# Gate projection with high and low weight halves packed in one stationary tile, and the stabiliser-row broadcast moved to split float32r operands

A Trainium2 kernel in raw Bass, reviewed for correctness before it was run.

## The reference

~~~python
import jax, jax.numpy as jnp
from jax import lax
import numpy as np
D_MODEL = 2048
BATCH = 1
SEQ = 256
DEPTH = 1
MLSTM_HEADS = 8
MLSTM_QK_DIM = D_MODEL // 16
MLSTM_V_DIM = D_MODEL // 8
MLSTM_QK_WIDTH = MLSTM_HEADS * MLSTM_QK_DIM
MLSTM_WIDTH = MLSTM_HEADS * MLSTM_V_DIM
CHUNK = 128
CONV_WIDTH = D_MODEL
CONV_K = 3
D_FF = ((8 * D_MODEL // 3 + 255) // 256) * 256
EPS = 1e-6
IN_SIZES = (MLSTM_QK_WIDTH, MLSTM_QK_WIDTH, MLSTM_WIDTH, MLSTM_WIDTH,
            MLSTM_HEADS, MLSTM_HEADS,
            CONV_WIDTH, CONV_WIDTH, CONV_WIDTH,
            D_MODEL, D_MODEL)
IN_WIDTH = sum(IN_SIZES)
kernel_name = "hybrid_mlstm_shortconv_gated_block"
def rmsnorm(x, g):
    xf = x.astype(jnp.float32)
    r = lax.rsqrt(jnp.mean(xf * xf, axis=-1, keepdims=True) + EPS)
    return (xf * r * g.astype(jnp.float32)).astype(x.dtype)
def split_columns(p):
    idx = []
    acc = 0
    for s in IN_SIZES[:-1]:
        acc += s
        idx.append(acc)
    return jnp.split(p, idx, axis=-1)
def mlstm_chunkwise(q, k, v, i_pre, f_pre):
    bsz, s_len, h, dk = q.shape
    dv = v.shape[-1]
    nc = s_len // CHUNK
    f32 = jnp.float32
    def to_chunks(t):
        return t.astype(f32).reshape(bsz, nc, CHUNK, h, -1).transpose(1, 0, 3, 2, 4)
    def gate_chunks(t):
        return t.astype(f32).reshape(bsz, nc, CHUNK, h).transpose(1, 0, 3, 2)
    log_f = jax.nn.log_sigmoid(f_pre.astype(f32))
    xs = (to_chunks(q), to_chunks(k), to_chunks(v), gate_chunks(i_pre), gate_chunks(log_f))
    causal = jnp.tril(jnp.ones((CHUNK, CHUNK), dtype=bool))
    def step(carry, inp):
        c_state, n_state, m_state = carry
        qc, kc, vc, li, lf = inp
        b = jnp.cumsum(lf, axis=-1)
        g = b[..., -1]
        dmat = b[..., :, None] - b[..., None, :] + li[..., None, :]
        dmat = jnp.where(causal, dmat, -jnp.inf)
        m_inter = b + m_state[..., None]
        m_comb = jnp.maximum(m_inter, jnp.max(dmat, axis=-1))
        w = jnp.exp(dmat - m_comb[..., None])
        scores = jnp.einsum('bhtk,bhsk->bhts', qc, kc) * w
        inter = jnp.exp(m_inter - m_comb)
        num = (jnp.einsum('bhts,bhsv->bhtv', scores, vc)
               + inter[..., None] * jnp.einsum('bhtk,bhkv->bhtv', qc, c_state))
        den = jnp.sum(scores, axis=-1) + inter * jnp.einsum('bhtk,bhk->bht', qc, n_state)
        h_out = num / jnp.maximum(jnp.abs(den), jnp.exp(-m_comb))[..., None]
        a = g[..., None] - b + li
        m_new = jnp.maximum(g + m_state, jnp.max(a, axis=-1))
        decay = jnp.exp(g + m_state - m_new)
        wk = jnp.exp(a - m_new[..., None])
        c_new = decay[..., None, None] * c_state + jnp.einsum('bhs,bhsk,bhsv->bhkv', wk, kc, vc)
        n_new = decay[..., None] * n_state + jnp.einsum('bhs,bhsk->bhk', wk, kc)
        return (c_new, n_new, m_new), h_out
    init = (jnp.zeros((bsz, h, dk, dv), f32), jnp.zeros((bsz, h, dk), f32), jnp.zeros((bsz, h), f32))
    _, hs = lax.scan(step, init, xs)
    return hs.transpose(1, 0, 3, 2, 4).reshape(bsz, s_len, h, dv)
def causal_depthwise_conv(u, w):
    s_len = u.shape[1]
    up = jnp.pad(u, ((0, 0), (CONV_K - 1, 0), (0, 0)))
    y = w[0] * up[:, 0:s_len]
    for j in range(1, CONV_K):
        y = y + w[j] * up[:, j:j + s_len]
    return y
def setup_inputs(seed: int = 0) -> dict:
    key = jax.random.key(seed)
    ks = jax.random.split(key, 16)
    f32 = jnp.float32
    nrm = lambda k, shape, scale: (jax.random.normal(k, shape, f32) * scale).astype(f32)
    x = jax.random.normal(ks[0], (BATCH, SEQ, D_MODEL), f32)
    norm_mix = 1.0 + nrm(ks[1], (DEPTH, D_MODEL), 0.02)
    w_in = nrm(ks[2], (DEPTH, D_MODEL, IN_WIDTH), D_MODEL ** -0.5)
    b_igate = nrm(ks[3], (DEPTH, MLSTM_HEADS), 0.1)
    b_fgate = (jnp.linspace(3.0, 6.0, MLSTM_HEADS, dtype=f32)[None, :]
               + nrm(ks[4], (DEPTH, MLSTM_HEADS), 0.1))
    conv_w = nrm(ks[5], (DEPTH, CONV_K, CONV_WIDTH), CONV_K ** -0.5)
    mh_norm = 1.0 + nrm(ks[6], (DEPTH, MLSTM_WIDTH), 0.02)
    w_branch_a = nrm(ks[7], (DEPTH, MLSTM_WIDTH, D_MODEL), MLSTM_WIDTH ** -0.5)
    w_branch_b = nrm(ks[8], (DEPTH, CONV_WIDTH, D_MODEL), CONV_WIDTH ** -0.5)
    w_out = nrm(ks[9], (DEPTH, D_MODEL, D_MODEL), D_MODEL ** -0.5)
    norm_ffn = 1.0 + nrm(ks[10], (DEPTH, D_MODEL), 0.02)
    w_gate = nrm(ks[11], (DEPTH, D_MODEL, D_FF), D_MODEL ** -0.5)
    w_up = nrm(ks[12], (DEPTH, D_MODEL, D_FF), D_MODEL ** -0.5)
    w_down = nrm(ks[13], (DEPTH, D_FF, D_MODEL), D_FF ** -0.5)
    norm_final = 1.0 + nrm(ks[14], (D_MODEL,), 0.02)
    return {"x": x, "norm_mix": norm_mix, "w_in": w_in, "b_igate": b_igate, "b_fgate": b_fgate,
            "conv_w": conv_w, "mh_norm": mh_norm, "w_branch_a": w_branch_a,
            "w_branch_b": w_branch_b, "w_out": w_out, "norm_ffn": norm_ffn,
            "w_gate": w_gate, "w_up": w_up, "w_down": w_down, "norm_final": norm_final}
def reference(x, norm_mix, w_in, b_igate, b_fgate, conv_w, mh_norm, w_branch_a,
              w_branch_b, w_out, norm_ffn, w_gate, w_up, w_down, norm_final):
    bsz, s_len, _ = x.shape
    for l in range(DEPTH):
        h = rmsnorm(x, norm_mix[l])
        proj = jnp.einsum('bsd,de->bse', h, w_in[l])
        q, k, v, o_pre, i_pre, f_pre, cb, cc, cx, ga, gb = split_columns(proj)
        q = q.reshape(bsz, s_len, MLSTM_HEADS, MLSTM_QK_DIM) * (MLSTM_QK_DIM ** -0.5)
        k = k.reshape(bsz, s_len, MLSTM_HEADS, MLSTM_QK_DIM)
        v = v.reshape(bsz, s_len, MLSTM_HEADS, MLSTM_V_DIM)
        hm = mlstm_chunkwise(q, k, v, i_pre + b_igate[l], f_pre + b_fgate[l])
        hm = hm * lax.rsqrt(jnp.mean(hm * hm, axis=-1, keepdims=True) + EPS)
        hm = hm.reshape(bsz, s_len, MLSTM_WIDTH) * mh_norm[l].astype(jnp.float32)
        hm = (jax.nn.sigmoid(o_pre.astype(jnp.float32)) * hm).astype(x.dtype)
        y_a = jnp.einsum('bse,ed->bsd', hm, w_branch_a[l])
        u = causal_depthwise_conv(cc * cx, conv_w[l])
        y_b = jnp.einsum('bse,ed->bsd', cb * u, w_branch_b[l])
        merged = jax.nn.sigmoid(ga) * y_a + jax.nn.sigmoid(gb) * y_b
        x = x + jnp.einsum('bsd,de->bse', merged, w_out[l])
        hf = rmsnorm(x, norm_ffn[l])
        act = jax.nn.silu(jnp.einsum('bsd,df->bsf', hf, w_gate[l])) * jnp.einsum('bsd,df->bsf', hf, w_up[l])
        x = x + jnp.einsum('bsf,fd->bsd', act, w_down[l])
    return rmsnorm(x, norm_final)
_drawn_inputs = setup_inputs
def setup_inputs(seed=0):
    import zlib
    import numpy as np
    out = dict(_drawn_inputs(seed))
    spreads = {}
    factors = {'b_igate': 64.0, 'mh_norm': 8.0, 'norm_ffn': 4.4, 'norm_final': 7.775}
    for name, (base, spread) in spreads.items():
        noise = np.random.default_rng([zlib.crc32(name.encode()), seed]).standard_normal(out[name].shape)
        drawn = base * np.exp(spread * noise) if base else spread * noise
        out[name] = __import__('jax').numpy.asarray(drawn.astype(out[name].dtype))
    for name, factor in factors.items():
        out[name] = (out[name] * factor).astype(out[name].dtype)
    return out
~~~

## The kernel before

This version passed the check below.

Parts that the change does not touch are left out, as marked.

~~~python
from contextlib import ExitStack
import numpy as np
import concourse.bass as bass
from concourse import mybir
ALU = mybir.AluOpType
ACT = mybir.ActivationFunctionType
AX = mybir.AxisListType
F32 = mybir.dt.float32
F32R = mybir.dt.float32r
P = 128
COLS = 512
RAW_SLOTS = 4
SPLIT_SLOTS = 2
KB = 4
MASKED = -1e30
def starts(turn):
    return isinstance(turn, int) and turn == 0
class Chunk:
    def __init__(self, at, turn=0, stride=0):
        self.at, self.turn, self.stride = at, turn, stride
    def count(self, more):
        return self.at + more + self.turn * self.stride
# ... lines 23 to 32 left out
def hybrid_block(nc, x, norm_mix, w_in, b_igate, b_fgate, conv_w, mh_norm, w_branch_a, w_branch_b,
                 w_out, norm_ffn, w_gate, w_up, w_down, norm_final, out):
    _, SEQ, D = x.shape
    H = b_igate.shape[1]
    DK, DV = D // 16, D // 8
    CHUNK = 128
    RT = SEQ // P
    KC = D // P
    F = w_gate.shape[2]
    FC = F // P
    NB = D // COLS
    FB = F // COLS
    TAPS = conv_w.shape[1]
    EPS = 1e-6
    QK_SCALE = float(DK) ** -0.5
    assert RT == 2 and CHUNK == P and DK == P and KC == 16 and NB == 4 and TAPS == 3
    C_QK, C_V, C_O = 0, 2 * H * DK, 2 * H * DK + H * DV
    C_GATES = C_O + H * DV
    C_CB = C_GATES + 2 * H
    C_CC, C_CX = C_CB + D, C_CB + 2 * D
    C_GA, C_GB = C_CB + 3 * D, C_CB + 4 * D
    BC = KC // KB
    G_QK = 0
    G_V = G_QK + 4 * BC
    G_CONV = G_V + 4 * BC
    G_O = G_CONV + 3 * NB * BC
    G_MERGE = G_O + NB * BC
    G_OUT = G_MERGE + 4 * NB * BC
    G_FFN = G_OUT + NB * BC
    G_DOWN = G_FFN + 2 * FB * BC
    G_END = G_DOWN + FC
    A_V, A_CONV = 4, 8
    A_O = A_CONV + 2 * NB
    A_MERGE = A_O + NB
    A_FFN = A_MERGE + 2 * NB
    V_MERGE = NB
    V_OUT = V_MERGE + 2 * NB
    V_FFN = V_OUT + NB
# ... lines 71 to 76 left out
    with ExitStack() as ctx:
        BASE = -(-nc.sbuf_base // 64) * 64
        CH = KB * COLS * 4
        AT = KC * SEQ * 4
        RING = BASE
# ... lines 82 to 84 left out
        Z = R3 + 2 * AT
# ... lines 86 to 88 left out
        w_hi = at("w_hi", [P, SPLIT_SLOTS, CH // 4], F32R, RING + RAW_SLOTS * CH)
        w_lo = at("w_lo", [P, SPLIT_SLOTS, CH // 4], F32R, RING + (RAW_SLOTS + SPLIT_SLOTS) * CH)
        xT_hi, xT_lo = at("xT_hi", [P, KC, SEQ], F32R, R1), at("xT_lo", [P, KC, SEQ], F32R, R1 + AT)
        cuT_hi, cuT_lo = at("cuT_hi", [P, KC, SEQ], F32R, R2), at("cuT_lo", [P, KC, SEQ], F32R, R2 + AT)
        hmT_hi, hmT_lo = at("hmT_hi", [P, KC, SEQ], F32R, R3), at("hmT_lo", [P, KC, SEQ], F32R, R3 + AT)
        xn = at("xn", [P, RT, D], F32, R2)
        GH = KC * P * 4
        wg_hi, wg_lo = at("wg_hi", [P, KC, P], F32R, R2 + AT), at("wg_lo", [P, KC, P], F32R, R2 + AT + GH)
        qk = at("qk", [P, RT, 2 * H * DK], F32, R3)
        s = R3 + RT * 2 * H * DK * 4
        head_qk = at("head_qk", [P, 2, 4, P], F32, s)
        head_qkT = at("head_qkT", [P, 2, 4, P], F32, s + 4096)
        head_w = at("head_w", [P, 2, RT, P], F32, s + 8192)
        head_sc = at("head_sc", [P, 2, RT, P], F32, s + 10240)
# ... lines 103 to 108 left out
        VX = RT * H * (DV + 1) * 4
# ... lines 110 to 112 left out
        wg_raw = at("wg_raw", [P, KC, 2 * H], F32, Z + 8192 + 512)
        s = Z + VX
        nat = at("nat", [P, RT, COLS], F32, s)
        pT = at("pT", [P, KB, SEQ + 32], F32, s + 4096)
        PAD = 32 - (TAPS - 1)
        diag = at("diag", [P, RT, P], F32, s)
        r_row = at("r_row", [64, SEQ], F32, s + 1024)
        ones_p = at("ones_p", [P, 64], F32, s + 2048)
        s += 4096 + KB * (SEQ + 32) * 4
        uT = at("uT", [P, KB, SEQ], F32, s)
        cbT = at("cbT", [P, KB, SEQ], F32, s + 4096)
        hm = at("hm", [P, RT, COLS], F32, s + 4096)
        s += 8192
        row = lambda name, k, n=RT: at(name, [H, n, P], F32, s + 1024 * k)
        r_a, r_lf, r_t, r_b, r_M, r_bM, r_negM = (row(n, k) for k, n in enumerate(
            ["r_a", "r_lf", "r_t", "r_b", "r_M", "r_bM", "r_negM"]))
        r_emc, r_wk, r_int = row("r_emc", 7), row("r_wk", 8, 1), at("r_int", [H, 1, P], F32, s + 8704)
        sel = [row("sel0", 0), row("sel1", 1)]
        s += 9216
        inter = at("inter", [P, DV + 1], F32, s)
        num = at("num", [P, DV + 1], F32, s + 1056)
        mT_hi, mT_lo = at("mT_hi", [P, KC, SEQ], F32R, Z), at("mT_lo", [P, KC, SEQ], F32R, Z + AT)
        gate = at("gate", [P, RT, COLS], F32, Z + 2 * AT)
        prod = at("prod", [P, RT, COLS], F32, Z + 2 * AT + 4096)
# ... lines 137 to 140 left out
        CONST = Z + 2 * AT + 12288
        assert s + 2 * 1056 <= CONST, (s, CONST)
        s = CONST
        ident = at("ident", [P, P], F32, s)
        causal = at("causal", [P, P], F32, s + 512)
        vecT = at("vecT", [P, 96], F32, s + 1024)
        ones = at("ones", [H, P], F32, s + 1408)
        cols = at("cols", [P, 6, H], F32, s + 1920)
        head_cols = at("head_cols", [P, 2, 6], F32, s + 2112)
        gate_bias = at("gate_bias", [H, 2], F32, s + 2176)
        half = at("half", [P, 2 * H], F32, s + 2208)
        ss = at("ss", [P, 2 * H], F32, s + 2272)
        rstd = at("rstd", [P, 2 * H], F32, s + 2336)
        ss1 = at("ss1", [P, RT, NB], F32, s + 2400)
        ssx = at("ssx", [P, 2, RT], F32, s + 2432)
        r_x = at("r_x", [P, 2, RT], F32, s + 2464)
        den = at("den", [P, 4], F32, s + 2496)
        sums = at("sums", [P, RT], F32, s + 2528)
        a_hi = at("a_hi", [P, 2, SEQ], F32R, CONST - 8192)
        a_lo = at("a_lo", [P, 2, SEQ], F32R, CONST - 8192 + 2048)
        assert s + 2560 <= nc.sbuf_usable_end, (s + 2560, nc.sbuf_usable_end)
        A_IN, WK, INT, EMC = 0, 2, 3, 4
        V_MIX, V_MH, V_FN, V_TAP = 0, KC, 2 * KC, 3 * KC
        ps = ctx.enter_context(nc.psum_tensor("ps", [P, 8, COLS], F32))
        def sem(name):
            return ctx.enter_context(nc.semaphore(name))
        raw_landed = [sem(f"raw_landed{n}") for n in range(RAW_SLOTS)]
# ... lines 168 to 173 left out
        x_again, final_landed, stored = sem("x_again"), sem("final_landed"), [sem("stored0"), sem("stored1")]
        setup, setup2 = sem("setup"), sem("setup2")
        x_squared, x_mean, x_rstd, diag_done = sem("x_squared"), sem("x_mean"), sem("x_rstd"), sem("diag_done")
        vec_turned, vec_ready = sem("vec_turned"), sem("vec_ready")
        x_turned, x_hi_done, x_lo_done = sem("x_turned"), sem("x_hi_done"), sem("x_lo_done")
        gw_hi, gw_lo, gates_done = sem("gw_hi"), sem("gw_lo"), sem("gates_done")
        rows_dve, rows_act, cols_turned, cols_ready = sem("rows_dve"), sem("rows_act"), sem("cols_turned"), sem("cols_ready")
        staged, turned, turned_out = sem("staged"), sem("turned"), sem("turned_out")
        selected, scored, weighed, exped, scores_done = (sem("selected"), sem("scored"), sem("weighed"),
                                                         sem("exped"), sem("scores_done"))
        kw_done, first_done, state_out, h0_done = sem("kw_done"), sem("first_done"), sem("state_out"), sem("h0_done")
        second_done, inter_out, h1_done, den_step = sem("second_done"), sem("inter_out"), sem("h1_done"), sem("den_step")
        cb_turned, cb_out = sem("cb_turned"), sem("cb_out")
# ... lines 187 to 198 left out
        GRP_HM, GRP_M, GRP_F = 0, NB, 2 * NB
        HI_HM, HI_M, HI_F = 0, NB * KB, NB * KB + NB
        @block.sync
        def _(sp):
# ... lines 203 to 213 left out
            def load_x(g):
                sp.dma_start(xn[:, :, g * COLS:(g + 1) * COLS],
                             x_rows[:, :, g * COLS:(g + 1) * COLS]).then_inc(x_landed[g], 16)
            sp.dma_start(vec_rows[V_MIX:V_MIX + KC, :], kp(norm_mix)).then_inc(small_landed[0], 16)
            load_x(0)
            sp.dma_start(vec_rows[V_MH:V_MH + KC, :], kp(mh_norm)).then_inc(small_landed[0], 16)
            sp.dma_start(vec_rows[V_FN:V_FN + KC, :], kp(norm_ffn)).then_inc(small_landed[0], 16)
            sp.dma_start(vec_rows[V_TAP:V_TAP + TAPS * KC, :],
                         conv_w.rearrange("o j (k p) -> (o j k) p", p=P)).then_inc(small_landed[0], 16)
            for q in range(BC):
# ... lines 224 to 230 left out
                if q + 1 < NB:
                    load_x(q + 1)
            sp.dma_start(wg_raw[:], w_in_k[:, :, C_GATES:C_GATES + 2 * H]).then_inc(small_landed[1], 16)
            sp.dma_start(gate_bias[:, 0:1], b_igate.rearrange("o h -> h o")).then_inc(small_landed[2], 16)
            sp.dma_start(gate_bias[:, 1:2], b_fgate.rearrange("o h -> h o")).then_inc(small_landed[2], 16)
            load_block(G_QK + BC, 0, 0, w_in_k, C_QK + COLS)
            for n in range(2, 4):
# ... lines 238 to 276 left out
        def _(pool):
            pool.memset(ident[:], 0.0).then_inc(setup, 1)
            pool.memset(causal[:], 0.0).then_inc(setup, 1)
            pool.wait_ge(setup, 2)
            pool.affine_select(out=ident[:], in_=ident[:], compare_op=ALU.not_equal, fill=1.0, base=0,
                               pattern=[[-1, P]], channel_multiplier=1).then_inc(setup, 1)
            pool.memset(half[:], -0.5).then_inc(setup, 1)
            pool.memset(ones[:], 1.0).then_inc(setup2, 1)
            pool.affine_select(out=causal[:], in_=causal[:], compare_op=ALU.is_ge, fill=MASKED, base=0,
                               pattern=[[1, P]], channel_multiplier=-1).then_inc(setup2, 1)
            pool.memset(ones_p[:], 1.0).then_inc(setup2, 1)
            pool.memset(wg_hi[:].bitcast(F32), 0.0).then_inc(setup2, 1)
            pool.memset(wg_lo[:].bitcast(F32), 0.0).then_inc(setup2, 1)
            def rstd_of(mean, source, total, result, squared, width, done):
                nc.gpsimd.tensor_scalar(out=total, in0=source, scalar1=1.0 / width, scalar2=EPS,
                                        op0=ALU.mult, op1=ALU.add).then_inc(mean, 1)
                pool.wait_ge(mean, squared)
                nc.gpsimd.tensor_tensor(out=result, in0=total, in1=half[:, 0:result.shape[1]],
                                        op=ALU.pow).then_inc(done, 1)
            pool.wait_ge(setup, 4)
            for r in range(RT):
                pool.wait_ge(x_squared, r + 1)
                rstd_of(x_mean, ssx[:, 0, r:r + 1], ssx[:, 1, r:r + 1], r_x[:, 0, r:r + 1], r + 1, D, x_rstd)
            pool.wait_ge(x_lo_done, KC)
            pool.wait_ge(gw_lo, 1)
            pool.memset(vx[:, :, :, DV:DV + 1], 1.0).then_inc(setup2, 1)
            pool.memset(pT[:, :, PAD:PAD + TAPS - 1], 0.0).then_inc(setup2, 1)
            qk_heads = qk[:].rearrange("p r (g n) -> p g r n", g=2)
            def stage(i):
                for b in range(2):
                    if not starts(i):
                        pool.wait_ge(h1_done, i * 2 + b - 1)
                    nc.gpsimd.tensor_copy(head_qk[:, b, :, :].rearrange("p (g r) n -> p g r n", g=2),
                                          qk_heads[:, :, :, bass.ds((i * 2 + b) * DK, DK)])
                    nc.gpsimd.tensor_copy(head_cols[:, b, :], cols[:, :, i * 2 + b]).then_inc(staged, 1)
            pool.wait_ge(act_out, A_V)
            pool.wait_ge(cols_ready, 1)
            stage(0)
            with pool.Fori(1, NB) as i:
                stage(i)
            pool.wait_ge(h_squared, RT * H)
            rstd_of(h_mean, ss[:], ss[:], rstd[:], 1, DV, h_rstd)
            pool.wait_ge(x1_summed, 1)
            rstd_of(x1_mean, sums[:], sums[:], r_x[:, 1, :], 1, D, x1_rstd)
            for r in range(RT):
                pool.wait_ge(y_total, r + 1)
                rstd_of(y_mean, sums[:, r:r + 1], ssx[:, 1, r:r + 1], r_x[:, 0, r:r + 1], r + 1, D, y_rstd)
        @block.scalar
        def _(act):
            copy = lambda o, i, **kw: nc.scalar.activation(o, i, ACT.Copy, **kw)
            def split(chunk):
                act.wait_ge(raw_landed[chunk.raw], chunk.landed())
                if not (isinstance(chunk.turn, int) and chunk.count(0) < SPLIT_SLOTS):
                    act.wait_ge(hi_used, chunk.count(1 - SPLIT_SLOTS))
                    act.wait_ge(lo_split, chunk.count(1 - SPLIT_SLOTS))
                copy(w_hi[:, chunk.split, :], w_raw[:, chunk.raw, :]).then_inc(hi_split, 1)
            def take(chunk, pair, dst, func=ACT.Copy):
                act.wait_ge(lo_used, chunk.count(1))
# ... lines 335 to 337 left out
            bank_kt = lambda b0: ps[:, b0:b0 + 2, :].rearrange("p b (k t) -> p (b k) t", k=2)
            def group_hi(n, dst, k0, step, scale_at=None):
                act.wait_ge(grp_turned, n)
                src = bank_kt(4)
                if scale_at is None:
                    copy(dst[:, bass.ds(k0, KB), :], src).then_inc(grp_hi, 1)
                    return
                for k in range(KB):
                    c = scale_at + k0 + k
                    copy(dst[:, k0 + k, :], src[:, k, :], scale=vecT[:, c:c + 1]).then_inc(grp_hi, 1)
            def x_high(g, ks=range(KB)):
                for k in ks:
# ... lines 350 to 354 left out
            act.wait_ge(vec_turned, 1)
            copy(vecT[:], ps[:, 2, 0:96]).then_inc(vec_ready, 1)
            act.wait_ge(vec_ready, 1)
            x_high(0, range(2))
            act.wait_ge(half_landed, 16)
            copy(w_hi[:, 0, 0:CH // 8], w_raw[:, 0, 0:CH // 8]).then_inc(half_hi, 1)
            x_high(0, range(2, KB))
            act.wait_ge(raw_landed[0], 16)
            copy(w_hi[:, 0, CH // 8:], w_raw[:, 0, CH // 8:]).then_inc(hi_split, 1)
            def qk_turn(i):
                for n in range(2):
# ... lines 366 to 369 left out
            for q in range(BC):
# ... lines 371 to 381 left out
                        act.wait_ge(x_squared, r)
                    nc.scalar.activation(sq_x[:], xn[:, r, :], ACT.Square,
                                         accum_out=ssx[:, 0, r:r + 1]).then_inc(x_squared, 1)
                if q == 3:
                    act.wait_ge(small_landed[1], 16)
                    act.wait_ge(setup2, 5)
                    copy(wg_hi[:, :, 0:64].rearrange("p k (g c) -> p k g c", g=2)[:, :, :, 0:H],
                         wg_raw[:].rearrange("p k (g c) -> p k g c", g=2)).then_inc(gw_hi, 1)
            act.wait_ge(x_rstd, RT)
            take(c, 0, qk[:, :, 0:COLS])
            for q in range(BC):
                c = Chunk(G_QK + BC + q)
                split(c.next())
            take(c, 1, qk[:, :, COLS:2 * COLS])
            with act.Fori(1, 2) as i:
                qk_turn(i)
            def gate_rows_1():
                act.wait_ge(rows_dve, 6)
                nc.scalar.activation(r_t[:], r_t[:], ACT.Exp).then_inc(rows_act, 1)
                act.wait_ge(rows_act, 1)
                nc.scalar.activation(r_t[:], r_t[:], ACT.Ln, bias=1.0).then_inc(rows_act, 1)
            def gate_rows_2():
                act.wait_ge(rows_dve, 15)
                nc.scalar.activation(r_wk[:, 0, :], r_a[:, 0, :], ACT.Exp, bias=r_negM[:, 0, P - 1:P])
                nc.scalar.activation(r_int[:, 0, :], r_negM[:, 1, :], ACT.Exp, bias=r_bM[:, 0, P - 1:P])
                nc.scalar.activation(r_emc[:], r_bM[:], ACT.Exp, scale=-1.0).then_inc(rows_act, 1)
            def v_turn(i):
                for n in range(2):
                    for q in range(BC):
                        c = Chunk(G_V + n * BC + q, i, 2 * BC)
                        split(c.next())
                        if starts(i) and n == 0 and q == 0:
                            act.wait_ge(setup2, 7)
                            gate_rows_1()
                        if starts(i) and n == 0 and q == 2:
# ... lines 417 to 426 left out
            def p_taken(d):
                act.wait_ge(p_turned, d + 1)
                if not starts(d):
                    act.wait_ge(cu_lo, d)
                copy(pT[:, :, 32:32 + SEQ], bank_kt(6)).then_inc(p_copied, 1)
                for k in range(KB):
                    last = copy(uT[:, k, :], bank_kt(6)[:, k, :],
                                scale=vecT[:, bass.ds(V_TAP + (TAPS - 1) * KC + k + d * KB, 1)])
                last.then_inc(p_read, 1)
            def cu_high(d):
                act.wait_ge(u_done, d + 1)
                copy(cuT_hi[:, bass.ds(d * KB, KB), :], uT[:]).then_inc(cu_hi, 1)
            def conv_turn(i):
                first = starts(i)
                def state(b):
                    act.wait_ge(first_done, i * 2 + b + 1)
                    copy(head_C[:, b, :], ps[:, 7, 0:DV + 1]).then_inc(state_out, 1)
                def carried(b):
                    act.wait_ge(second_done, i * 2 + b + 1)
                    if not (first and b == 0):
                        act.wait_ge(h1_done, i * 2 + b)
                    copy(inter[:], ps[:, 7, 0:DV + 1], scale=head_cols[:, b, INT:INT + 1]).then_inc(inter_out, 1)
                for j in range(3 * BC):
                    c = Chunk(G_CONV + j, i, 3 * BC)
# ... lines 451 to 453 left out
                    if j == 2:
# ... lines 455 to 457 left out
                        for b in range(2):
                            act.wait_ge(turned, i * 2 + b + 1)
                            copy(head_qkT[:, b, 0:2, :], ps[:, 6 + b, 0:2 * P], scale=QK_SCALE)
                            copy(head_qkT[:, b, 2:4, :], ps[:, 6 + b, 2 * P:4 * P]).then_inc(turned_out, 1)
                    if j == 3:
                        if not first:
# ... lines 464 to 471 left out
                    if j == 5:
                        act.wait_ge(cb_turned, i + 1)
                        if not first:
                            act.wait_ge(u_done, i)
                        copy(cbT[:], bank_kt(6)).then_inc(cb_out, 1)
                    if j == 6:
                        state(0)
# ... lines 479 to 590 left out
            for r in range(RT):
# ... lines 592 to 598 left out
                for n in range(NB // 2):
                    act.wait_ge(y_gained, r * (NB // 2) + n + 1)
                    part = y[:, r, (NB // 2 + n) * COLS:(NB // 2 + n + 1) * COLS]
                    copy(part, part, scale=r_x[:, 0, r:r + 1]).then_inc(y_right, 1)
        @block.vector
        def _(dve):
            V = nc.vector
            def split(chunk):
# ... lines 607 to 609 left out
                V.tensor_tensor(w_lo[:, chunk.split, :], w_raw[:, chunk.raw, :],
                                w_hi[:, chunk.split, :].bitcast(F32), ALU.subtract).then_inc(lo_split, 1)
            bank_kt = lambda b0: ps[:, b0:b0 + 2, :].rearrange("p b (k t) -> p (b k) t", k=2)
            def group_lo(n, steps, dst, hi, k0, scale_at=None):
                src = bank_kt(4)
                if scale_at is None:
                    dve.wait_ge(grp_hi, steps + 1)
                    V.tensor_tensor(dst[:, bass.ds(k0, KB), :], src, hi[:, bass.ds(k0, KB), :].bitcast(F32),
                                    ALU.subtract).then_inc(grp_lo, 1)
                    return
                for k in range(KB):
# ... lines 621 to 626 left out
            def x_low(g):
                for k in range(KB):
# ... lines 629 to 631 left out
                    V.scalar_tensor_tensor(
                        out=xT_lo[:, c, :], in0=bank_kt(4 + 2 * (g % 2))[:, k, :],
                        scalar=vecT[:, V_MIX + c:V_MIX + c + 1], in1=xT_hi[:, c, :].bitcast(F32),
                        op0=ALU.mult, op1=ALU.subtract).then_inc(x_lo_done, 1)
            x_low(0)
            split(Chunk(G_QK))
            for q in range(BC):
# ... lines 639 to 641 left out
                if q == 3:
                    dve.wait_ge(x_rstd, RT)
                    dve.wait_ge(setup, 3)
                    for r in range(RT):
                        V.tensor_scalar(out=diag[:, r, :], in0=ident[:], scalar1=r_x[:, 0, r:r + 1], scalar2=None,
                                        op0=ALU.mult).then_inc(diag_done, 1)
                    dve.wait_ge(gw_hi, 1)
                    V.tensor_tensor(wg_lo[:, :, 0:64].rearrange("p k (g c) -> p k g c", g=2)[:, :, :, 0:H],
                                    wg_raw[:].rearrange("p k (g c) -> p k g c", g=2),
                                    wg_hi[:, :, 0:64].rearrange("p k (g c) -> p k g c", g=2)[:, :, :, 0:H].bitcast(F32),
                                    ALU.subtract).then_inc(gw_lo, 1)
            with dve.Fori(1, 4) as i:
                for q in range(BC):
                    split(Chunk(G_QK + q, i, BC).next())
            def step(ins, n):
                ins.then_inc(rows_dve, 1)
                dve.wait_ge(rows_dve, n)
            def gate_rows_1():
                dve.wait_ge(gates_done, 1)
                dve.wait_ge(small_landed[2], 32)
                flat_row = lambda r: r[:].rearrange("h r t -> h (r t)")
                step(V.tensor_copy(r_row[:], ps[0:64, 7, 0:SEQ]), 1)
                V.tensor_tensor(flat_row(r_a), ps[0:H, 6, 0:SEQ], r_row[0:H, :], ALU.mult).then_inc(rows_dve, 1)
                step(V.tensor_tensor(flat_row(r_lf), ps[32:32 + H, 6, 0:SEQ], r_row[32:32 + H, :], ALU.mult), 3)
                V.tensor_scalar(out=r_a[:], in0=r_a[:], scalar1=gate_bias[:, 0:1], scalar2=None,
                                op0=ALU.add).then_inc(rows_dve, 1)
                step(V.tensor_scalar(out=r_lf[:], in0=r_lf[:], scalar1=gate_bias[:, 1:2], scalar2=None,
                                     op0=ALU.add), 5)
                V.scalar_tensor_tensor(out=r_t[:], in0=r_lf[:], scalar=-1.0, in1=r_lf[:], op0=ALU.mult,
                                       op1=ALU.min).then_inc(rows_dve, 1)
            def gate_rows_2():
                dve.wait_ge(rows_dve, 6)
                dve.wait_ge(rows_act, 2)
                step(V.scalar_tensor_tensor(out=r_lf[:], in0=r_lf[:], scalar=0.0, in1=r_t[:], op0=ALU.min,
                                            op1=ALU.subtract), 7)
                V.tensor_tensor_scan(r_b[:, 0, :], ones[:], r_lf[:, 0, :], 0.0, ALU.mult, ALU.add).then_inc(rows_dve, 1)
                step(V.tensor_tensor_scan(r_b[:, 1, :], ones[:], r_lf[:, 1, :], 0.0, ALU.mult, ALU.add), 9)
                step(V.tensor_tensor(r_a[:], r_a[:], r_b[:], ALU.subtract), 10)
                step(V.tensor_tensor_scan(r_M[:, 0, :], ones[:], r_a[:, 0, :], 0.0, ALU.mult, ALU.max), 11)
                step(V.tensor_tensor(r_bM[:, 0, :], r_M[:, 0, :], r_b[:, 0, :], ALU.add), 12)
                step(V.tensor_tensor_scan(r_M[:, 1, :], ones[:], r_a[:, 1, :], r_bM[:, 0, P - 1:P], ALU.mult,
                                          ALU.max), 13)
                V.tensor_tensor(r_bM[:, 1, :], r_M[:, 1, :], r_b[:, 1, :], ALU.add).then_inc(rows_dve, 1)
                V.tensor_scalar(out=r_negM[:], in0=r_M[:], scalar1=-1.0, scalar2=None,
                                op0=ALU.mult).then_inc(rows_dve, 1)
            for q in range(BC):
                split(Chunk(G_V + q).next())
                if q == 0:
                    dve.wait_ge(setup2, 7)
                    gate_rows_1()
                if q == 1:
                    gate_rows_2()
            with dve.Fori(1, 4) as i:
                for q in range(BC):
                    split(Chunk(G_V + q, i, BC).next())
            dve.wait_ge(cols_turned, 1)
            V.tensor_copy(cols[:].rearrange("p a h -> p (a h)"), ps[:, 7, 0:6 * H]).then_inc(cols_ready, 1)
            def tap(d, j):
                for k in range(KB):
# ... lines 701 to 705 left out
            def conv_low(d):
                dve.wait_ge(cu_hi, d + 1)
                V.tensor_tensor(cuT_lo[:, bass.ds(d * KB, KB), :], uT[:],
                                cuT_hi[:, bass.ds(d * KB, KB), :].bitcast(F32), ALU.subtract).then_inc(cu_lo, 1)
            def conv_0(d):
                dve.wait_ge(p_read, d + 1)
                tap(d, 1)
            def conv_1(d):
# ... lines 714 to 716 left out
                dve.wait_ge(cb_out, d + 1)
                V.tensor_tensor(uT[:], uT[:], cbT[:], ALU.mult).then_inc(u_done, 1)
            def conv_turn(i):
                first = starts(i)
                def normalise(b, source, emc, dst, steps, done):
                    d = source[:, DV:DV + 1]
                    V.tensor_scalar(out=den[:, 0:1], in0=d, scalar1=head_cols[:, b, emc:emc + 1], scalar2=None,
                                    op0=ALU.max).then_inc(den_step, 1)
                    dve.wait_ge(den_step, steps + 1)
                    V.scalar_tensor_tensor(out=den[:, 1:2], in0=d, scalar=-1.0, in1=den[:, 0:1], op0=ALU.mult,
                                           op1=ALU.max).then_inc(den_step, 1)
                    dve.wait_ge(den_step, steps + 2)
                    V.reciprocal(den[:, 2:3], den[:, 1:2]).then_inc(den_step, 1)
                    dve.wait_ge(den_step, steps + 3)
                    V.tensor_scalar(out=dst, in0=source[:, 0:DV], scalar1=den[:, 2:3], scalar2=None,
                                    op0=ALU.mult).then_inc(done, 1)
                STEPS = 7
                def h_first(b):
# ... lines 735 to 737 left out
                def h_second(b):
                    dve.wait_ge(inter_out, i * 2 + b + 1)
                    V.tensor_tensor(num[:], ps[:, 6, 0:DV + 1], inter[:], ALU.add).then_inc(den_step, 1)
                    dve.wait_ge(den_step, i * (2 * STEPS) + b * STEPS + 4)
                    normalise(b, num[:], EMC + 1, vx[:, 1, i * 2 + b, 0:DV],
                              i * (2 * STEPS) + b * STEPS + 4, h1_done)
                for j in range(3 * BC):
# ... lines 745 to 747 left out
                        conv_0(i - 1)
                    if j == 1:
                        if not first:
                            dve.wait_ge(scored, i * 2)
                        else:
                            dve.wait_ge(cols_turned, 1)
                        for b in range(2):
                            V.tensor_scalar(out=sel[b][:], in0=r_negM[:], scalar1=ident[0:H, bass.ds(i * 2 + b, 1)],
                                            scalar2=None, op0=ALU.mult).then_inc(selected, 1)
                        if not first:
                            conv_1(i - 1)
                    if j == 2 and not first:
                        conv_low(i - 1)
                    if j == 3:
                        for b in range(2):
                            dve.wait_ge(scored, i * 2 + b + 1)
                            V.tensor_tensor(head_w[:, b, :, :], ps[:, 6 + b, 2 * P:4 * P].rearrange("p (r t) -> p r t", r=RT),
                                            causal[:].rearrange("p (o t) -> p o t", o=1).to_broadcast([P, RT, P]),
                                            ALU.add).then_inc(weighed, 1)
                        for b in range(2):
                            dve.wait_ge(exped, i * 2 + b + 1)
                            if not first:
                                dve.wait_ge(second_done, i * 2)
                            V.tensor_tensor(head_sc[:, b, :, :], ps[:, 6 + b, 0:2 * P].rearrange("p (r t) -> p r t", r=RT),
                                            head_w[:, b, :, :], ALU.mult).then_inc(scores_done, 1)
                    if j == 4:
                        for b in range(2):
                            dve.wait_ge(staged, i * 2 + b + 1)
                            V.tensor_scalar(out=head_kw[:, b, :], in0=head_qk[:, b, 2, :],
                                            scalar1=head_cols[:, b, WK:WK + 1], scalar2=None,
                                            op0=ALU.mult).then_inc(kw_done, 1)
                    if j == 6:
                        h_first(0)
# ... lines 781 to 815 left out
            def merge_turn(i):
                first = starts(i)
                for j in range(4 * BC):
# ... lines 819 to 825 left out
                    if j == 3 + BC:
                        dve.wait_ge(lo_used, c.count(1))
                        dve.wait_ge(act_out, A_MERGE + 1 + i * 2)
                        V.tensor_tensor(prod[:], ps[:, 2:4, :], gate[:], ALU.mult).then_inc(dve_out, 1)
                dve.wait_ge(lo_used, c.count(1))
                dve.wait_ge(act_out, A_MERGE + 2 + i * 2)
# ... lines 832 to 896 left out
            for r in range(RT):
# ... lines 898 to 902 left out
                for n in range(NB):
                    dve.wait_ge(down_done, r * NB + n + 1)
                    V.tensor_tensor(block_of(x1, n), ps[:, 4 * r + n, :], block_of(x1, n), ALU.add).then_inc(y_sum, 1)
                dve.wait_ge(y_sum, (r + 1) * NB)
                gained(0)
                dve.wait_ge(y_squared, (r + 1) * NB)
                V.tensor_reduce(sums[:, r:r + 1], ss1[:, r, :], axis=AX.X, op=ALU.add).then_inc(y_total, 1)
                gained(1)
                dve.wait_ge(y_rstd, r + 1)
                for n in range(NB // 2):
                    V.scalar_tensor_tensor(out=block_of(y, n), in0=block_of(x1, n), scalar=r_x[:, 0, r:r + 1],
                                           in1=g_final[:, n * COLS:(n + 1) * COLS], op0=ALU.mult,
                                           op1=ALU.mult).then_inc(y_left, 1)
        @block.tensor
        def _(pe):
            T = nc.tensor
            def project(chunk, banks, hi, lo, q, midway=None):
                rows = lambda part, k, r: part[:, q * KB + k, r * P:(r + 1) * P]
                first = isinstance(chunk.turn, int) and chunk.count(0) == G_QK
# ... lines 922 to 940 left out
                last.then_inc(lo_used, 1)
            def turn_block(source, bank, done, each_bank=False):
                for k in range(KB):
                    for r in range(RT):
# ... lines 945 to 959 left out
            pe.wait_ge(small_landed[0], 64)
            T.transpose(ps[:, 2, 0:96], vec_rows[:], ident[0:96, 0:96]).then_inc(vec_turned, 1)
            turn_x(0)
            warm(12)
# ... lines 964 to 973 left out
                    for q in range(BC):
                        project(Chunk(at_chunk + n * BC + q, i, 2 * BC), 2 * n, xT_hi, xT_lo, q)
            with pe.Fori(1, 2) as i:
                two_blocks(G_QK, i, 0)
            pe.wait_ge(gw_lo, 1)
            for k in range(KC):
                T.matmul(ps[:, 6, 0:SEQ], wg_hi[:, k, :], xT_hi[:, k, :], start=(k == 0), stop=False)
                T.matmul(ps[:, 6, 0:SEQ], wg_hi[:, k, :], xT_lo[:, k, :], start=False, stop=False)
                last = T.matmul(ps[:, 6, 0:SEQ], wg_lo[:, k, :], xT_hi[:, k, :], start=False, stop=(k == KC - 1))
            pe.wait_ge(diag_done, RT)
            pe.wait_ge(setup2, 3)
            for r in range(RT):
                last = T.matmul(ps[0:64, 7, r * P:(r + 1) * P], ones_p[:], diag[:, r, :], start=True, stop=True)
            last.then_inc(gates_done, 1)
            with pe.Fori(0, 2) as i:
                two_blocks(G_V, i, A_V)
            pe.wait_ge(rows_act, 3)
            for n, r in enumerate((r_a[:, 0, :], r_a[:, 1, :], r_wk[:, 0, :], r_int[:, 0, :], r_emc[:, 0, :],
                                   r_emc[:, 1, :])):
                last = T.matmul(ps[:, 7, n * H:(n + 1) * H], r, ident[0:H, 0:H], start=True, stop=True)
            last.then_inc(cols_turned, 1)
            def conv_turn(i):
# ... lines 996 to 1001 left out
                def head_scores(b):
                    pe.wait_ge(turned_out, i * 2 + b + 1)
                    pe.wait_ge(selected, i * 2 + b + 1)
                    for r in range(RT):
                        T.matmul(ps[:, 6 + b, r * P:(r + 1) * P], head_qkT[:, b, 2 + r, :], head_qkT[:, b, r, :],
                                 start=True, stop=True)
                    T.matmul(ps[:, 6 + b, 2 * P:4 * P], ones[:], sel[b][:], start=True, stop=True).then_inc(scored, 1)
                def head_first(b):
                    pe.wait_ge(scores_done, i * 2 + b + 1)
                    pe.wait_ge(kw_done, i * 2 + b + 1)
                    v = vx[:, 0, i * 2 + b, :]
                    T.matmul(ps[:, 6, 0:DV + 1], head_sc[:, b, 0, :], v, start=True, stop=True)
                    T.matmul(ps[:, 7, 0:DV + 1], head_kw[:, b, :], v, start=True, stop=True).then_inc(first_done, 1)
                def head_second(b):
                    pe.wait_ge(state_out, i * 2 + b + 1)
                    pe.wait_ge(h0_done, i * 2 + b + 1)
                    T.matmul(ps[:, 6, 0:DV + 1], head_sc[:, b, 1, :], vx[:, 1, i * 2 + b, :], start=True, stop=True)
                    T.matmul(ps[:, 7, 0:DV + 1], head_qkT[:, b, 1, :], head_C[:, b, :], start=True,
                             stop=True).then_inc(second_done, 1)
                for j in range(3 * BC):
                    if j == 0:
# ... lines 1023 to 1163 left out
            ALL = range(NB)
# ... lines 1165 to 1212 left out
_INS = ["x", "norm_mix", "w_in", "b_igate", "b_fgate", "conv_w", "mh_norm", "w_branch_a", "w_branch_b",
        "w_out", "norm_ffn", "w_gate", "w_up", "w_down", "norm_final"]
def kernel(**inputs):
# ... lines 1216 to 1219 left out
    for name in _INS:
        a = np.ascontiguousarray(inputs[name])
        arrays[f"in_{name}"] = a
        args.append(nc.dram_tensor(f"in_{name}", a.shape, mybir.dt.from_np(a.dtype), kind="ExternalInput").ap())
    out = nc.dram_tensor("out_y", inputs["x"].shape, F32, kind="ExternalOutput").ap()
# ... lines 1225 to 1228 left out
~~~

## The change

The gate weights' high and low float32r parts now share one 128-column tile, `wg`, so the gate projection takes two matmuls per K block instead of three. VectorE then adds the two row groups. The per-head broadcast of `r_negM` also leaves fp32: its high and low parts sit on partitions 0–7 and 32–39 of `neg`, a selector `pick` chooses both rows of a head, and a single float32r matmul against `ones` sums and broadcasts them. The aim is less TensorE time at practically unchanged precision.

~~~diff
--- before.py
+++ after.py
@@ -91,10 +91,9 @@
         xT_hi, xT_lo = at("xT_hi", [P, KC, SEQ], F32R, R1), at("xT_lo", [P, KC, SEQ], F32R, R1 + AT)
         cuT_hi, cuT_lo = at("cuT_hi", [P, KC, SEQ], F32R, R2), at("cuT_lo", [P, KC, SEQ], F32R, R2 + AT)
         hmT_hi, hmT_lo = at("hmT_hi", [P, KC, SEQ], F32R, R3), at("hmT_lo", [P, KC, SEQ], F32R, R3 + AT)
         xn = at("xn", [P, RT, D], F32, R2)
-        GH = KC * P * 4
-        wg_hi, wg_lo = at("wg_hi", [P, KC, P], F32R, R2 + AT), at("wg_lo", [P, KC, P], F32R, R2 + AT + GH)
+        wg = at("wg", [P, KC, P], F32R, R2 + AT)
         qk = at("qk", [P, RT, 2 * H * DK], F32, R3)
         s = R3 + RT * 2 * H * DK * 4
         head_qk = at("head_qk", [P, 2, 4, P], F32, s)
         head_qkT = at("head_qkT", [P, 2, 4, P], F32, s + 4096)
@@ -115,10 +114,10 @@
         nat = at("nat", [P, RT, COLS], F32, s)
         pT = at("pT", [P, KB, SEQ + 32], F32, s + 4096)
         PAD = 32 - (TAPS - 1)
         diag = at("diag", [P, RT, P], F32, s)
-        r_row = at("r_row", [64, SEQ], F32, s + 1024)
-        ones_p = at("ones_p", [P, 64], F32, s + 2048)
+        r_row = at("r_row", [P, SEQ], F32, s + 1024)
+        ones_p = at("ones_p", [P, P], F32, s + 2048)
         s += 4096 + KB * (SEQ + 32) * 4
         uT = at("uT", [P, KB, SEQ], F32, s)
         cbT = at("cbT", [P, KB, SEQ], F32, s + 4096)
         hm = at("hm", [P, RT, COLS], F32, s + 4096)
@@ -126,9 +125,10 @@
         row = lambda name, k, n=RT: at(name, [H, n, P], F32, s + 1024 * k)
         r_a, r_lf, r_t, r_b, r_M, r_bM, r_negM = (row(n, k) for k, n in enumerate(
             ["r_a", "r_lf", "r_t", "r_b", "r_M", "r_bM", "r_negM"]))
         r_emc, r_wk, r_int = row("r_emc", 7), row("r_wk", 8, 1), at("r_int", [H, 1, P], F32, s + 8704)
-        sel = [row("sel0", 0), row("sel1", 1)]
+        neg = at("neg", [64, RT, P], F32R, s + 1024 * 2)
+        sel = [at(f"sel{b}", [64, RT, P], F32R, s + 1024 * b) for b in range(2)]
         s += 9216
         inter = at("inter", [P, DV + 1], F32, s)
         num = at("num", [P, DV + 1], F32, s + 1056)
         mT_hi, mT_lo = at("mT_hi", [P, KC, SEQ], F32R, Z), at("mT_lo", [P, KC, SEQ], F32R, Z + AT)
@@ -143,9 +143,9 @@
         s = CONST
         ident = at("ident", [P, P], F32, s)
         causal = at("causal", [P, P], F32, s + 512)
         vecT = at("vecT", [P, 96], F32, s + 1024)
-        ones = at("ones", [H, P], F32, s + 1408)
+        ones = at("ones", [64, P], F32R, s + 1408)
         cols = at("cols", [P, 6, H], F32, s + 1920)
         head_cols = at("head_cols", [P, 2, 6], F32, s + 2112)
         gate_bias = at("gate_bias", [H, 2], F32, s + 2176)
         half = at("half", [P, 2 * H], F32, s + 2208)
@@ -157,9 +157,10 @@
         den = at("den", [P, 4], F32, s + 2496)
         sums = at("sums", [P, RT], F32, s + 2528)
         a_hi = at("a_hi", [P, 2, SEQ], F32R, CONST - 8192)
         a_lo = at("a_lo", [P, 2, SEQ], F32R, CONST - 8192 + 2048)
-        assert s + 2560 <= nc.sbuf_usable_end, (s + 2560, nc.sbuf_usable_end)
+        pick = at("pick", [64, H], F32, s + 2560)
+        assert s + 2592 <= nc.sbuf_usable_end, (s + 2592, nc.sbuf_usable_end)
         A_IN, WK, INT, EMC = 0, 2, 3, 4
         V_MIX, V_MH, V_FN, V_TAP = 0, KC, 2 * KC, 3 * KC
         ps = ctx.enter_context(nc.psum_tensor("ps", [P, 8, COLS], F32))
         def sem(name):
@@ -176,8 +177,9 @@
         x_squared, x_mean, x_rstd, diag_done = sem("x_squared"), sem("x_mean"), sem("x_rstd"), sem("diag_done")
         vec_turned, vec_ready = sem("vec_turned"), sem("vec_ready")
         x_turned, x_hi_done, x_lo_done = sem("x_turned"), sem("x_hi_done"), sem("x_lo_done")
         gw_hi, gw_lo, gates_done = sem("gw_hi"), sem("gw_lo"), sem("gates_done")
+        neg_hi, neg_lo = sem("neg_hi"), sem("neg_lo")
         rows_dve, rows_act, cols_turned, cols_ready = sem("rows_dve"), sem("rows_act"), sem("cols_turned"), sem("cols_ready")
         staged, turned, turned_out = sem("staged"), sem("turned"), sem("turned_out")
         selected, scored, weighed, exped, scores_done = (sem("selected"), sem("scored"), sem("weighed"),
                                                          sem("exped"), sem("scores_done"))
@@ -280,14 +282,14 @@
             pool.wait_ge(setup, 2)
             pool.affine_select(out=ident[:], in_=ident[:], compare_op=ALU.not_equal, fill=1.0, base=0,
                                pattern=[[-1, P]], channel_multiplier=1).then_inc(setup, 1)
             pool.memset(half[:], -0.5).then_inc(setup, 1)
-            pool.memset(ones[:], 1.0).then_inc(setup2, 1)
+            pool.memset(ones[:].bitcast(F32), 1.0).then_inc(setup2, 1)
             pool.affine_select(out=causal[:], in_=causal[:], compare_op=ALU.is_ge, fill=MASKED, base=0,
                                pattern=[[1, P]], channel_multiplier=-1).then_inc(setup2, 1)
             pool.memset(ones_p[:], 1.0).then_inc(setup2, 1)
-            pool.memset(wg_hi[:].bitcast(F32), 0.0).then_inc(setup2, 1)
-            pool.memset(wg_lo[:].bitcast(F32), 0.0).then_inc(setup2, 1)
+            pool.memset(wg[:].bitcast(F32), 0.0).then_inc(setup2, 1)
+            pool.memset(neg[:].bitcast(F32), 0.0).then_inc(setup2, 1)
             def rstd_of(mean, source, total, result, squared, width, done):
                 nc.gpsimd.tensor_scalar(out=total, in0=source, scalar1=1.0 / width, scalar2=EPS,
                                         op0=ALU.mult, op1=ALU.add).then_inc(mean, 1)
                 pool.wait_ge(mean, squared)
@@ -384,9 +386,9 @@
                                          accum_out=ssx[:, 0, r:r + 1]).then_inc(x_squared, 1)
                 if q == 3:
                     act.wait_ge(small_landed[1], 16)
                     act.wait_ge(setup2, 5)
-                    copy(wg_hi[:, :, 0:64].rearrange("p k (g c) -> p k g c", g=2)[:, :, :, 0:H],
+                    copy(wg[:, :, 0:64].rearrange("p k (g c) -> p k g c", g=2)[:, :, :, 0:H],
                          wg_raw[:].rearrange("p k (g c) -> p k g c", g=2)).then_inc(gw_hi, 1)
             act.wait_ge(x_rstd, RT)
             take(c, 0, qk[:, :, 0:COLS])
             for q in range(BC):
@@ -395,17 +397,18 @@
             take(c, 1, qk[:, :, COLS:2 * COLS])
             with act.Fori(1, 2) as i:
                 qk_turn(i)
             def gate_rows_1():
-                act.wait_ge(rows_dve, 6)
+                act.wait_ge(rows_dve, 8)
                 nc.scalar.activation(r_t[:], r_t[:], ACT.Exp).then_inc(rows_act, 1)
                 act.wait_ge(rows_act, 1)
                 nc.scalar.activation(r_t[:], r_t[:], ACT.Ln, bias=1.0).then_inc(rows_act, 1)
             def gate_rows_2():
-                act.wait_ge(rows_dve, 15)
+                act.wait_ge(rows_dve, 17)
                 nc.scalar.activation(r_wk[:, 0, :], r_a[:, 0, :], ACT.Exp, bias=r_negM[:, 0, P - 1:P])
                 nc.scalar.activation(r_int[:, 0, :], r_negM[:, 1, :], ACT.Exp, bias=r_bM[:, 0, P - 1:P])
                 nc.scalar.activation(r_emc[:], r_bM[:], ACT.Exp, scale=-1.0).then_inc(rows_act, 1)
+                copy(neg[0:H, :, :], r_negM[:]).then_inc(neg_hi, 1)
             def v_turn(i):
                 for n in range(2):
                     for q in range(BC):
                         c = Chunk(G_V + n * BC + q, i, 2 * BC)
@@ -645,11 +648,10 @@
                     for r in range(RT):
                         V.tensor_scalar(out=diag[:, r, :], in0=ident[:], scalar1=r_x[:, 0, r:r + 1], scalar2=None,
                                         op0=ALU.mult).then_inc(diag_done, 1)
                     dve.wait_ge(gw_hi, 1)
-                    V.tensor_tensor(wg_lo[:, :, 0:64].rearrange("p k (g c) -> p k g c", g=2)[:, :, :, 0:H],
-                                    wg_raw[:].rearrange("p k (g c) -> p k g c", g=2),
-                                    wg_hi[:, :, 0:64].rearrange("p k (g c) -> p k g c", g=2)[:, :, :, 0:H].bitcast(F32),
+                    part = lambda c: wg[:, :, c:c + 64].rearrange("p k (g c) -> p k g c", g=2)[:, :, :, 0:H]
+                    V.tensor_tensor(part(64), wg_raw[:].rearrange("p k (g c) -> p k g c", g=2), part(0).bitcast(F32),
                                     ALU.subtract).then_inc(gw_lo, 1)
             with dve.Fori(1, 4) as i:
                 for q in range(BC):
                     split(Chunk(G_QK + q, i, BC).next())
@@ -659,29 +661,32 @@
             def gate_rows_1():
                 dve.wait_ge(gates_done, 1)
                 dve.wait_ge(small_landed[2], 32)
                 flat_row = lambda r: r[:].rearrange("h r t -> h (r t)")
-                step(V.tensor_copy(r_row[:], ps[0:64, 7, 0:SEQ]), 1)
-                V.tensor_tensor(flat_row(r_a), ps[0:H, 6, 0:SEQ], r_row[0:H, :], ALU.mult).then_inc(rows_dve, 1)
-                step(V.tensor_tensor(flat_row(r_lf), ps[32:32 + H, 6, 0:SEQ], r_row[32:32 + H, :], ALU.mult), 3)
-                V.tensor_scalar(out=r_a[:], in0=r_a[:], scalar1=gate_bias[:, 0:1], scalar2=None,
-                                op0=ALU.add).then_inc(rows_dve, 1)
-                step(V.tensor_scalar(out=r_lf[:], in0=r_lf[:], scalar1=gate_bias[:, 1:2], scalar2=None,
-                                     op0=ALU.add), 5)
+                step(V.tensor_copy(r_row[:], ps[:, 7, 0:SEQ]), 1)
+                for n, (at_row, r) in enumerate(((0, r_a), (32, r_lf), (64, r_t), (96, r_b))):
+                    V.tensor_tensor(flat_row(r), ps[at_row:at_row + H, 6, 0:SEQ], r_row[at_row:at_row + H, :],
+                                    ALU.mult).then_inc(rows_dve, 1)
+                dve.wait_ge(rows_dve, 5)
+                V.scalar_tensor_tensor(out=r_a[:], in0=r_a[:], scalar=gate_bias[:, 0:1], in1=r_t[:], op0=ALU.add,
+                                       op1=ALU.add).then_inc(rows_dve, 1)
+                step(V.scalar_tensor_tensor(out=r_lf[:], in0=r_lf[:], scalar=gate_bias[:, 1:2], in1=r_b[:],
+                                            op0=ALU.add, op1=ALU.add), 7)
                 V.scalar_tensor_tensor(out=r_t[:], in0=r_lf[:], scalar=-1.0, in1=r_lf[:], op0=ALU.mult,
                                        op1=ALU.min).then_inc(rows_dve, 1)
             def gate_rows_2():
-                dve.wait_ge(rows_dve, 6)
+                dve.wait_ge(rows_dve, 8)
                 dve.wait_ge(rows_act, 2)
                 step(V.scalar_tensor_tensor(out=r_lf[:], in0=r_lf[:], scalar=0.0, in1=r_t[:], op0=ALU.min,
-                                            op1=ALU.subtract), 7)
-                V.tensor_tensor_scan(r_b[:, 0, :], ones[:], r_lf[:, 0, :], 0.0, ALU.mult, ALU.add).then_inc(rows_dve, 1)
-                step(V.tensor_tensor_scan(r_b[:, 1, :], ones[:], r_lf[:, 1, :], 0.0, ALU.mult, ALU.add), 9)
-                step(V.tensor_tensor(r_a[:], r_a[:], r_b[:], ALU.subtract), 10)
-                step(V.tensor_tensor_scan(r_M[:, 0, :], ones[:], r_a[:, 0, :], 0.0, ALU.mult, ALU.max), 11)
-                step(V.tensor_tensor(r_bM[:, 0, :], r_M[:, 0, :], r_b[:, 0, :], ALU.add), 12)
-                step(V.tensor_tensor_scan(r_M[:, 1, :], ones[:], r_a[:, 1, :], r_bM[:, 0, P - 1:P], ALU.mult,
-                                          ALU.max), 13)
+                                            op1=ALU.subtract), 9)
+                V.tensor_tensor_scan(r_b[:, 0, :], ones[0:H, :].bitcast(F32), r_lf[:, 0, :], 0.0, ALU.mult,
+                                     ALU.add).then_inc(rows_dve, 1)
+                step(V.tensor_tensor_scan(r_b[:, 1, :], ones[0:H, :].bitcast(F32), r_lf[:, 1, :], 0.0, ALU.mult, ALU.add), 11)
+                step(V.tensor_tensor(r_a[:], r_a[:], r_b[:], ALU.subtract), 12)
+                step(V.tensor_tensor_scan(r_M[:, 0, :], ones[0:H, :].bitcast(F32), r_a[:, 0, :], 0.0, ALU.mult, ALU.max), 13)
+                step(V.tensor_tensor(r_bM[:, 0, :], r_M[:, 0, :], r_b[:, 0, :], ALU.add), 14)
+                step(V.tensor_tensor_scan(r_M[:, 1, :], ones[0:H, :].bitcast(F32), r_a[:, 1, :], r_bM[:, 0, P - 1:P], ALU.mult,
+                                          ALU.max), 15)
                 V.tensor_tensor(r_bM[:, 1, :], r_M[:, 1, :], r_b[:, 1, :], ALU.add).then_inc(rows_dve, 1)
                 V.tensor_scalar(out=r_negM[:], in0=r_M[:], scalar1=-1.0, scalar2=None,
                                 op0=ALU.mult).then_inc(rows_dve, 1)
             for q in range(BC):
@@ -690,8 +695,13 @@
                     dve.wait_ge(setup2, 7)
                     gate_rows_1()
                 if q == 1:
                     gate_rows_2()
+                if q == 3:
+                    dve.wait_ge(neg_hi, 1)
+                    V.tensor_tensor(neg[32:32 + H, :, :], r_negM[:], neg[0:H, :, :].bitcast(F32),
+                                    ALU.subtract).then_inc(neg_lo, 1)
+                    V.tensor_tensor(pick[:], ident[0:64, 0:H], ident[0:64, 32:32 + H], ALU.add).then_inc(neg_lo, 1)
             with dve.Fori(1, 4) as i:
                 for q in range(BC):
                     split(Chunk(G_V + q, i, BC).next())
             dve.wait_ge(cols_turned, 1)
@@ -750,10 +760,11 @@
                         if not first:
                             dve.wait_ge(scored, i * 2)
                         else:
                             dve.wait_ge(cols_turned, 1)
+                            dve.wait_ge(neg_lo, 2)
                         for b in range(2):
-                            V.tensor_scalar(out=sel[b][:], in0=r_negM[:], scalar1=ident[0:H, bass.ds(i * 2 + b, 1)],
+                            V.tensor_scalar(out=sel[b][:], in0=neg[:].bitcast(F32), scalar1=pick[:, bass.ds(i * 2 + b, 1)],
                                             scalar2=None, op0=ALU.mult).then_inc(selected, 1)
                         if not first:
                             conv_1(i - 1)
                     if j == 2 and not first:
@@ -976,15 +987,14 @@
             with pe.Fori(1, 2) as i:
                 two_blocks(G_QK, i, 0)
             pe.wait_ge(gw_lo, 1)
             for k in range(KC):
-                T.matmul(ps[:, 6, 0:SEQ], wg_hi[:, k, :], xT_hi[:, k, :], start=(k == 0), stop=False)
-                T.matmul(ps[:, 6, 0:SEQ], wg_hi[:, k, :], xT_lo[:, k, :], start=False, stop=False)
-                last = T.matmul(ps[:, 6, 0:SEQ], wg_lo[:, k, :], xT_hi[:, k, :], start=False, stop=(k == KC - 1))
+                T.matmul(ps[:, 6, 0:SEQ], wg[:, k, :], xT_hi[:, k, :], start=(k == 0), stop=False)
+                last = T.matmul(ps[:, 6, 0:SEQ], wg[:, k, :], xT_lo[:, k, :], start=False, stop=(k == KC - 1))
             pe.wait_ge(diag_done, RT)
             pe.wait_ge(setup2, 3)
             for r in range(RT):
-                last = T.matmul(ps[0:64, 7, r * P:(r + 1) * P], ones_p[:], diag[:, r, :], start=True, stop=True)
+                last = T.matmul(ps[:, 7, r * P:(r + 1) * P], ones_p[:], diag[:, r, :], start=True, stop=True)
             last.then_inc(gates_done, 1)
             with pe.Fori(0, 2) as i:
                 two_blocks(G_V, i, A_V)
             pe.wait_ge(rows_act, 3)
~~~

## The check

The check is the build for the chip, then a run in the instruction-level simulator with its race detector on. The run must end, and the outputs must be finite and agree with the reference within bounds. The ways it can end:

A. it passes
B. a data race: two accesses to the same memory (SBUF, PSUM or DRAM) that nothing orders, a PSUM bank conflict among them
C. a semaphore race: a wait that different increments can meet, or an increment or clear that is not ordered with a wait and can change what the wait sees
D. deadlock or hang: instructions wait on each other for ever, whether the build finds the cycle, the simulator stops, or the run times out
E. NaN or inf turns up in an output or on the way
F. wrong values: finite, but they differ from the reference by more than the check allows
G. a read of memory that was never written or still holds another tile's data, or an access out of bounds
H. the build refuses the kernel: no space, an operand or instruction that the hardware rules do not allow, or a check of the builder such as low-precision accumulation
I. the chip stops the program with an error

## The review, before the run

**Packed gates.** `wg` is zeroed by Pool (setup2 = 4). ACT fills columns 0–7 and 32–39 after `act.wait_ge(setup2, 5)`. DVE fills 64–71 and 96–103 after `gw_hi`, and PE waits for `gw_lo`. That chain orders the memset before both writers and before PE. Each of the 16 K blocks multiplies `wg` by `xT_hi` and `xT_lo`, so rows 0/32 hold the high-weight products and rows 64/96 the low ones. Their sum is the full product, low×low included. `start` is set only at k = 0.

**Bank 7.** The `ones_p` matmul now writes all 128 partitions. The earlier readers of banks 6 and 7, `x_high` and `x_low`, precede `gw_hi`/`gw_lo` on their engines. `r_row` is then fully initialised. `ones_p` grows to 512 bytes and ends at s+2560, inside `nat`'s 4096 bytes.

**rows_dve.**
- The copy makes 1, the four products 2–5, the bias additions 6 and 7, and `r_t` 8.
- Then `r_lf` is 9, the scans 10 and 11, `r_a` 12, `r_M` 13, `r_bM` 14, `r_M` 15, `r_bM` 16 and `r_negM` 17.
- ACT's waits of 8 and 17 match. `r_t` and `r_b` serve as scratch for the low rows. Both have been read by 7, which is waited for before either is overwritten.

**setup2.** There are still five early increments plus two later ones, so the waits of 3, 5 and 7 keep their meaning.

**neg shares bytes with r_t.** This place deserves the least trust.
- Pool zeroes 64 partitions; `r_t` touches only 0–7, after DVE's `dve.wait_ge(setup2, 7)`.
- ACT's `copy(neg[0:H, :, :], r_negM[:])` follows rows_dve 17, so the last read of `r_t` (step 9) is over.
- DVE writes partitions 32–39 after `neg_hi`, which also orders its read of `r_negM`. Rows 8–31 and 40–63 stay zero.
- `neg` must live through the conv phase. It occupies Z+35392 to Z+36416. The shown conv buffers end at Z+33344 (`cbT`, `hm`) or start at Z+42560 (`inter`). `gate` overlaps it, but `gate` also covers the end of `cbT`, so it can only be a buffer for after conv.

**sel.** Its 64-partition tiles cover `r_a` and `r_lf`. The first write waits for `cols_turned` and `neg_lo` 2; later trips wait for `scored`. All 64 rows are written. `pick` has ones at p = h and p = 32 + h, so each product is an exact copy or zero. `ones` is 1.0 on 64 partitions, and PE has passed setup2 3 before reading it.

**Deadlock.** DVE waits for `neg_hi` at q == 3, after its split. The visible ACT condition places q == 2 work after that trip's split. The second gate stage needs only rows_dve 17, produced at DVE's q == 1. Nothing ACT needs to get there lies behind the new DVE wait. `neg_hi` rises once and `neg_lo` twice, outside any runtime loop.

**Operand rules.** The new VectorE reads start at partitions 64 and 96 in both PSUM and SBUF, with only one PSUM input each, and write to partition 0 as the 32-row case already did. The broadcast matmul has float32r on both sides, K = 64, N = 256. The bitcast memset of `ones` follows the accepted form of the weight tile. `ones` ends exactly at `cols`. `pick` adds 32 bytes past `sums`; the ring, three regions and Z area give an end near BASE + 211488, against the roughly 208 KiB (212992 bytes) usable that the Trainium skill's SBUF page states.

**Numerics.** The low part of `neg` is again rounded to float32r, so the error is a second-order remainder on values of tens. The column copies in `cols` remain fp32. No infinities are introduced.

Remaining doubt lies in omitted lines: an alias over `neg`, or another use of `ones`.

Chances: A 0.87, B 0.04, C 0.01, D 0.01, E 0.01, F 0.02, G 0.01, H 0.03, I 0.00

Forecast: A

## The result

The version passed the check.

## Why

The check settles the outcome: the run ended, the race detector was quiet and the values were within bounds. The reasons below come from the code; no variant with one line removed is shown, so every slip named here is not run.

**`neg` on the bytes of `r_t`.** Both start at row base + 2048.
- Pool zeroes all 64 partitions as the fifth `setup2` increment. DVE first writes `r_t` after `dve.wait_ge(setup2, 7)`.
- ACT overwrites partitions 0–7 after `act.wait_ge(rows_dve, 17)`. The last reader of `r_t` is counted at 9.
- DVE writes partitions 32–39 after `dve.wait_ge(neg_hi, 1)`, so it subtracts a finished high part.
- The zero rows 8–31 and 40–63 must survive into conv. `neg` lies at Z+35392 to Z+36416. The printed conv buffers stop by Z+33344, or are the `sel` tiles, which stop at Z+35392 where `neg` begins, or start at Z+42560 or later.
- A memset limited to the 16 used rows would have left the other rows of `neg` unwritten, unless an omitted buffer had filled them; unwritten bytes are NaN in the simulator. Multiplying by a zero in `pick` does not remove a NaN.

**The counts of `rows_dve`.** The single copy, four products and two additions give 1 + 4 + 2 = 7, `r_t` makes 8 and `r_negM` makes 17. Every total past the products moved up by two, and both ACT waits moved with it. With the old 6, ACT could have started `Exp` on `r_t` while it still held the low row products. With the old 15, ACT could have read `r_negM` before it was written.

**`r_t` and `r_b` as scratch.** The addition into `r_lf` goes through `step(..., 7)`, so both additions have finished before `r_t` is rewritten. `r_b` is rewritten by the scans only after 9.

**The packed product.** Columns 0–7 and 32–39 of `wg` hold high parts, 64–71 and 96–103 low parts. `part(0)` and `part(64)` address the same inner pattern 64 columns apart. Two matmuls against `xT_hi` and `xT_lo` give all four products, and the two `scalar_tensor_tensor` additions join rows 0 with 64 and 32 with 96. `r_row` and `ones_p` were widened together with it. An `ones_p` left at 64 columns yields only 64 output rows, so rows 64 and 96 of bank 7 would have had no scale, if the build had taken it at all.

**The broadcast.** `pick` has a one at partitions h and 32 + h, so `sel` holds exact copies or zeros. The `ones` matmul over K = 64 adds high and low. `dve.wait_ge(neg_lo, 2)` covers both the low part and `pick`; a wait for 1 would not by itself have covered `pick`, and whether the other waits in between, such as the one for `cols_turned`, order that read is not shown. On later trips `dve.wait_ge(scored, i * 2)` keeps both `sel` tiles until the two broadcast matmuls of the trip before have read them.

**The new wait at `q == 3`.** DVE produces `rows_dve` 17 at `q == 1`, earlier in its own stream. The wait for 17 in ACT's second gate stage therefore depends on nothing that stands behind the new wait.

**Not settled.** ACT's call of the second gate stage, the addresses of several tiles and the last PSUM readers before the gate matmuls are in lines left out. That they are sound follows from the pass, not from printed code. The size of the remaining numerical error and any gain in time are not shown either.

## On a chip

No chip run is shown. The simulator's float32r rounding stands in for the silicon's in both new matmul paths, and nothing shown compares the two. The VectorE page of the Trainium skill makes instructions whose operands start in a new quadrant wait for earlier ones and ties its hang to two SBUF inputs in different quadrants; the printed new instructions have none such, so by that page they do not start that hang, and the waits it describes are a matter of timing.

## The review in hindsight

The forecast was right. The deciding step was the byte range of `neg`: "It occupies Z+35392 to Z+36416", set against the ends of the conv buffers, together with the finding that "the last read of `r_t` (step 9) is over" when ACT writes at 17. The running count of `rows_dve` closed the other likely slip, a stale wait value.

Three steps claimed a little more than the printed lines carry. The list of shown conv buffers left out the `sel` tiles, which lie from Z+33344 to Z+35392 and end where `neg` begins, so its conclusion still holds. The sentence that the bank 6 and 7 readers "precede `gw_hi`/`gw_lo` on their engines" rests partly on loop lines left out. The survival of the zero rows was argued for the conv phase; the stretch from Pool's early memset to the gate stage was not listed. Apart from `r_t`, which touches only partitions 0–7, the printed buffers of that stretch do clear the range (`nat` ends at Z+20544, `wg_raw` at Z+9728). The review did name an alias over `neg` in omitted lines as its remaining doubt.

## What to carry to other kernels

When instructions are added to a chain that counts on one semaphore, recount the whole chain and compare every wait on every engine; here two more increments moved the waits 6 and 15 to 8 and 17. When a tile widens from a few partitions to many on shared bytes, check who initialises the added rows and whether they survive until the last read, since multiplying by zero does not clean unwritten memory. Where two VectorE writes raise the same semaphore, check that a reader of both waits for the count of the later one; the Trainium skill's VectorE page says the pipeline drain alone does not make a same-engine read after write safe.
